# A change to a kernel

A Trainium2 kernel in Tile. Each change is traced through the code before it is run; then its result is given, and at the end why.

## The inputs

From the reference program:

~~~python
D_MODEL = 1024
BATCH = 1
SEQ = 256
DEPTH = 1
D_MIX = D_MODEL
D_CONV = D_MIX // 2
D_RET = D_MIX - D_CONV
N_RET_HEADS = 4
RET_HEAD_DIM = D_RET // N_RET_HEADS
CONV_WIDTH = 31
CHUNK = 128
D_FF = ((8 * D_MODEL // 3 + 255) // 256) * 256
D_PLE = 256
ROPE_BASE = 10000.0
EPS = 1e-6
D_IN = 2 * D_CONV + 4 * D_RET
DEPTH_2 = 2
GRID_W = 64
CTX_LEN = 256
N_MIXERS = 2
HEAD_DIM = 64
DA_HEADS = D_MODEL // (2 * HEAD_DIM)
NA_HEADS = D_MODEL // HEAD_DIM
NA_WIN_ROWS = 8
NA_WIN_COLS = 16
D_FF_2 = ((8 * D_MODEL + 3 * 256 - 1) // (3 * 256)) * 256
ROPE_THETA = 10000.0
Q_BLOCK = 128
_drawn_inputs = setup_inputs
def setup_inputs(seed=0):
    out = dict(first_inputs(seed))
    for name, value in second_inputs(seed + 1).items():
        if name != "x":
            out[name + "_2"] = value
    return out
def setup_inputs(seed=0):
    import zlib
    import numpy as np
    out = dict(_drawn_inputs(seed))
    spreads = {}
    factors = {'mix_pre_norm': 4.377,
     'conv_dw_b': 4.599,
     'conv_ln_w': 8.0,
     'conv_ln_b': 8.0,
     'mix_post_norm': 7.416,
     'ffn_pre_norm': 7.502,
     'ffn_post_norm': 8.0,
     'ple_post_norm': 8.0,
     'ada_b_2': 4.408,
     'norm_mix_2': 8.0,
     'norm_ffn_2': 5.067,
     'da_lambda_q1_2': 7.526,
     'da_lambda_k1_2': 8.0,
     'da_subln_2': 8.0,
     'na_rpb_2': 200.0,
     'norm_final_2': 23.274}
    for name, (base, spread) in spreads.items():
        noise = np.random.default_rng([zlib.crc32(name.encode()), seed]).standard_normal(out[name].shape)
        drawn = base * np.exp(spread * noise) if base else spread * noise
        out[name] = __import__('jax').numpy.asarray(drawn.astype(out[name].dtype))
    for name, factor in factors.items():
        out[name] = (out[name] * factor).astype(out[name].dtype)
    return out
~~~

## The kernel

This version passes the check below. Parts that the changes do not touch are left out, as marked.

~~~python
from contextlib import ExitStack, nullcontext
import concourse.bass as bass
import concourse.tile as tile
from concourse import mybir
from concourse._compat import with_exitstack
F32 = mybir.dt.float32
F32R = mybir.dt.float32r
AF = mybir.ActivationFunctionType
ALU = mybir.AluOpType
AX = mybir.AxisListType
PSUM = bass.MemoryType.PSUM
P = 128
D = 1024
KD = D // P
T = 256
FF = 2816
KF = FF // P
KH = KF // 2
NCONV = 31
EPS = 1e-6
ADA1 = 2
LAST = 5
DVE_TAPS = 31, 0, 0, 0
U4_ACT = 2
SB_AT = 1
XCAT = 2
FILLS = 6, 1, 5, 3, 1, 12, 1, 5, 99
WO_AT = {1: (0,), 2: (1, 2), 3: (3,), 4: (4,), 5: (5,), 6: (6,), 7: (7,)}
WIDE2 = 4
LAM_INIT = 0.2
NEG = -1.0e30
V_MIXPRE, V_MIXPOST, V_FFNPRE, V_FFNPOST, V_PLEPOST = 0, 8, 16, 24, 32
V_NMIX, V_NFFN, V_FINAL = 40, 56, 72
V_ADAB = 80
V_DWB, V_LNW, V_LNB, V_SUBLN, V_DWW = 176, 180, 184, 188, 189
V_MASK = V_DWW + 128
V_DWT = V_MASK + 32
V_ALL = V_DWT + 4 * NCONV
C_ID, C_AC, C_AS = 0, 128, 384
C_ALL = 640
R_C, R_S, R_DEC = 0, 256, 512
R_ALL = 512 + 1024
def f32(ap):
    return ap.bitcast(F32)
@with_exitstack
def body(ctx, tc, a):
    nc = tc.nc
    pe, act, dve, pool = nc.tensor, nc.scalar, nc.vector, nc.gpsimd
    const = ctx.enter_context(tc.tile_pool(name="const", bufs=1))
    resp = ctx.enter_context(tc.tile_pool(name="res", bufs=1))
    actp = ctx.enter_context(tc.tile_pool(name="act", bufs=1))
    wp = ctx.enter_context(tc.tile_pool(name="w", bufs=3))
    tmp = ctx.enter_context(tc.tile_pool(name="tmp", bufs=1))
    small = ctx.enter_context(tc.tile_pool(name="small", bufs=8))
    pmm = ctx.enter_context(tc.tile_pool(name="pmm", bufs=3, space=PSUM))
    pss = ctx.enter_context(tc.tile_pool(name="pss", bufs=2, space=PSUM))
    pst = ctx.enter_context(tc.tile_pool(name="pst", bufs=2, space=PSUM))
    pso = ctx.enter_context(tc.tile_pool(name="pso", bufs=1, space=PSUM))
    def bank(pool_, tag):
        return pool_.tile([P, 512], F32, tag=tag, name=tag)
    RINGS = {"x": 16, "q": 12, "pt": 4, "o": 8}
    def slot(ring, dt=F32):
        return actp.tile([P, 512], dt, tag=ring, name=ring, bufs=RINGS[ring])
    def ring(i):
        return "q" if i < 10 else "pt" if i < 14 else "o"
    def tmp1(tag="t1", bufs=4):
        return tmp.tile([P, 256], F32, tag=tag, name=tag, bufs=bufs)
    def tmp2(tag="t2", bufs=3):
        return tmp.tile([P, 512], F32, tag=tag, name=tag, bufs=bufs)
    h = [resp.tile([P, T], F32, name=f"h{k}") for k in range(KD)]
    hc2 = [resp.tile([P, 2 * T], F32, name=f"hc{k}") for k in range(KD // 2)]
    hc = [hc2[k // 2][:, (k % 2) * T:(k % 2 + 1) * T] for k in range(KD)]
    vec = const.tile([P, V_ALL], F32, name="vec")
    tab = const.tile([P, C_ALL], F32, name="tab")
    act.dma_start(out=vec[:, :8], in_=a["vec"][:, :8])
    act.dma_start(out=h[0], in_=a["x"][:, 0, :])
    ident = tab[:, C_ID:C_ID + P]
    ones = const.tile([P, P], F32, name="ones")
    dve.memset(ones, 1.0)
    first = small.tile([P, 1], F32, tag="first", name="first", bufs=1)
    act.activation(first, ones[:, 0:1], AF.Silu)
    def col(base, k=0):
        return vec[:, base + k:base + k + 1]
    last_load, last_conv = [None], [None, None]
    def load(src, n, tag="raw", bufs=4, after=None):
        raw = wp.tile([P, 1024], F32, tag=tag, name=tag, bufs=bufs)
        with tc.issue_after(after) if after is not None else nullcontext():
            dma = nc.sync.dma_start(out=raw[:, :n], in_=src)
        last_load[0] = dma.ins
        return raw
    def weights(src, sizes, raws=()):
        out, s = [], 0
        for n in sizes:
            hi = wp.tile([P, 1024], F32R, tag="hi", name="hi", bufs=5)
            lo = wp.tile([P, 1024], F32R, tag="lo", name="lo", bufs=5)
            raw = raws[len(out)] if raws else load(src[:, s:s + n], n)
            last_conv[:] = [act.copy(hi[:, :n], raw[:, :n]).ins,
                            dve.tensor_tensor(lo[:, :n], raw[:, :n], f32(hi[:, :n]), op=ALU.subtract).ins]
            out.append((hi, lo))
            s += n
        return out
    def per_k(parts, counts, cols):
        return [tuple(t[:, k * cols:(k + 1) * cols] for t in part) for part, n in zip(parts, counts) for k in range(n)]
    def w_blocks(src, raws=()):
        return [per_k([part], [KD], P) for part in weights(src, (1024, 1024), raws)]
    def w_wide(src):
        return per_k(weights(src, (1024, 1024)), (4, 4), T)
    def split(src, hi, lo):
        act.copy(hi, src)
        return dve.tensor_tensor(lo, src, f32(hi), op=ALU.subtract)
    def split_scaled(src, c, hi, lo):
        act.activation(hi, src, AF.Copy, scale=c)
        return dve.scalar_tensor_tensor(out=lo, in0=src, scalar=c, in1=f32(hi), op0=ALU.mult, op1=ALU.subtract)
    last_mm = [None]
    last_exp = [None]
    def both_free(mm):
        if last_exp[0] is not None:
            tc.add_manual_dep(mm.ins, last_exp[0].name, mybir.DependencyInfo(
                mybir.DependencyClass.NoSync, mybir.DependencyReason.DATA), reason="both banks")
    def mm3(out, w, xs, first=True, last=True):
        n = len(xs)
        for k in range(n):
            (wh, wl), (xh, xl) = w[k], xs[k]
            pe.matmul(out, wh, xh, start=first and k == 0, stop=False)
            pe.matmul(out, wh, xl, start=False, stop=False)
            last_mm[0] = pe.matmul(out, wl, xh, start=False, stop=last and k == n - 1).ins
    def mm3_wide(out, w, xs, first=True, last=True):
        n = len(xs)
        for k in range(n):
            (wh, wl), x = w[k], xs[k]
            end = last and k == n - 1
            if end:
                pe.matmul(out[:, :T], wl, x[:, :T], start=False, stop=False)
            last_mm[0] = pe.matmul(out, wh, x, start=first and k == 0, stop=end).ins
            if not end:
                last_mm[0] = pe.matmul(out[:, :T], wl, x[:, :T], start=False, stop=False).ins
    def halves(ps):
        t = tmp1()
        dve.tensor_reduce(out=t, in_=ps.rearrange("p (j t) -> p t j", j=2), axis=AX.X, op=ALU.add)
        return t
    def mm3_tok(out, w, xs, ts_, first=True, last=True):
        n = len(xs)
        for k in range(n):
            (wh, wl), (xh, xl) = w[k], xs[k]
            pe.matmul(out, xh[:, ts_], wh, start=first and k == 0, stop=False)
            pe.matmul(out, xh[:, ts_], wl, start=False, stop=False)
            last_mm[0] = pe.matmul(out, xl[:, ts_], wh, start=False, stop=last and k == n - 1).ins
    CS = (slice(0, P), slice(P, 2 * P))
    def behind(ins):
        return tc.issue_after(ins) if ins is not None else nullcontext()
    def part(xs, v):
        return [(xh[:, v * T:(v + 1) * T], xl[:, v * T:(v + 1) * T]) for xh, xl in xs]
    mhalf = const.tile([P, 4], F32, name="mhalf")
    dve.memset(mhalf, -0.5)
    def inv_sqrt(out, src, scale):
        n = out.shape[-1]
        dve.tensor_scalar(out=out, in0=src, scalar1=scale, scalar2=EPS, op0=ALU.mult, op1=ALU.add)
        pool.tensor_tensor(out, out, mhalf[:, :n], op=ALU.pow)
    class Stat:
        def __init__(self, n, of=1024):
            self.n, self.of, self.acc, self.left = n, of, None, of // P
        def add(self, src):
            n = self.n
            self.left -= 1
            if self.acc is None:
                self.acc = tmp1("acc", 3)
                act.activation(self.acc[:, :n], src, AF.Square)
                return
            sq = tmp1("sq", 2)
            self.last_sq = act.activation(sq[:, :n], src, AF.Square).ins
            if self.left:
                self.last_add = dve.tensor_tensor(self.acc[:, :n], self.acc[:, :n], sq[:, :n], op=ALU.add).ins
            else:
                self.last = sq
        def rstd(self, r=None, columns=False, keep=True, fill=None):
            nt = self.n // P
            ps = bank(pst, "t")
            for src in (self.acc, self.last):
                for t in range(nt):
                    mm = pe.matmul(ps[:, t:t + 1], src[:, t * P:(t + 1) * P], ones[:, 0:1],
                                   start=src is self.acc and t == 0, stop=src is self.last and t == nt - 1)
            if fill:
                fill[0](mm.ins)
            v = small.tile([P, 4], F32, tag="rv", name="rv", bufs=4)
            inv_sqrt(v[:, :nt], ps[:, :nt], 1.0 / self.of)
            pb = bank(pst, "t")
            for t in range(nt):
                mm = pe.matmul(pb[:, t * P:(t + 1) * P], v[:, t:t + 1].to_broadcast([P, P]), ident, start=True, stop=True)
            if fill:
                fill[1](mm.ins)
            if not keep:
                return pb
            if r is None:
                r = tmp1("rstd", 3)
            act.copy(r[:, :self.n], pb[:, :self.n])
            return (r, v) if columns else r
    sb = const.tile([P, 2, D], F32, name="sb")
    mod = [const.tile([P, 6, KD, 2], F32, name=f"mod{i}") for i in range(2)]
    def ada_finish(i, comp, t0, t1, src):
        m = mod[i][:, comp, t0:t1]
        b0 = V_ADAB + i * 48 + comp * 8
        dve.tensor_tensor(m, src, vec[:, b0 + t0:b0 + t1].unsqueeze(2).to_broadcast([P, t1 - t0, 2]), op=ALU.add)
        if comp in (1, 4):
            w0 = (V_NMIX if comp == 1 else V_NFFN) + i * 8
            dve.scalar_tensor_tensor(
                out=m, in0=m, scalar=1.0, in1=vec[:, w0 + t0:w0 + t1].unsqueeze(2).to_broadcast([P, t1 - t0, 2]),
                op0=ALU.add, op1=ALU.mult)
    def ada_dve(i, comp, after, tiles=range(KD), acc=None):
        if acc is None:
            acc = small.tile([P, KD, 2], F32, tag="adacc", name="adacc", bufs=2)
        for n in tiles:
            raw = load(a["ada"][(i * 6 + comp) * KD + n], 1024, "adaw", 2, after[0])
            for v in range(2):
                junk = tmp.tile([P, D], F32, tag="junk", name="junk", bufs=1)
                with tc.issue_after(after[1]):
                    dve.scalar_tensor_tensor(
                        out=junk, in0=raw, scalar=1.0, in1=sb[:, v], op0=ALU.mult, op1=ALU.mult, accum_out=acc[:, n, v:v + 1])
        if tiles[-1] < KD - 1:
            return acc
        ada_finish(i, comp, 0, KD, acc)
    def mcol(i, comp, k, v):
        return mod[i][:, comp, k, v:v + 1]
    ps = bank(pmm, "mm")
    xs = []
    for ks in ((0,), (1,), (2, 3), (4, 5), (6, 7)):
        raw = load(a["w_in"][0][:, ks[0] * T:(ks[-1] + 1) * T], len(ks) * T)
        for k in ks:
            if k:
                nc.sync.dma_start(out=h[k], in_=a["x"][:, k, :])
        (w,) = weights(None, (len(ks) * T,), [raw])
        for k in ks:
# ... lines 232 to 234 left out
            for j in range(2):
                c0 = (k - ks[0]) * T + j * P
                mm3(ps[:, j * T:(j + 1) * T], [tuple(z[:, c0:c0 + P] for z in w)], xs[-1:], k + j == 0, k == KD - 1 and j == 1)
    nc.sync.dma_start(out=vec[:, 8:], in_=a["vec"][:, 8:])
    def in_products(i):
        w = w_blocks(a["w_in"][i])
        ps = bank(pso, "o") if i == 3 else bank(pmm, "mm")
        for j in range(2):
            mm3(ps[:, j * T:(j + 1) * T], w[j], xs)
        return ps
    def times_r(ps):
        t = tmp2()
        dve.tensor_tensor(t.rearrange("p (j t) -> p j t", j=2), ps.rearrange("p (j t) -> p j t", j=2),
                          rx[:, :T].unsqueeze(1).to_broadcast([P, 2, T]), op=ALU.mult)
        return t
    PAD = NCONV - 1
    nc.sync.dma_start(out=tab, in_=a["tab"])
    st = Stat(T)
    with tc.issue_after(last_conv[0]), tc.issue_after(last_conv[1]):
        for k in range(KD):
            st.add(h[k])
# ... lines 256 to 259 left out
    for c in range(4):
        if c:
            ps = in_products(c)
        conv_pin = last_conv[1]
        gu = times_r(ps)
        sg = tmp1()
# ... lines 266 to 271 left out
        if nd < NCONV:
            cw = [slot("x") for _ in range(2)]
            with tc.issue_after(conv_pin):
                for i in range(nd // 16, 2):
                    d0 = V_DWW + c * 32 + i * 16
# ... lines 277 to 304 left out
    dve.tensor_tensor(sm, sm, conv_y[3], op=ALU.add)
    pm = bank(pst, "t")
    pe.matmul(pm[:, :T], ones, sm, start=True, stop=True)
    st = Stat(T, 512)
    for c in range(4):
        dve.scalar_tensor_tensor(out=conv_y[c], in0=pm[:, :T], scalar=-1.0 / 512, in1=conv_y[c], op0=ALU.mult, op1=ALU.add)
        st.add(conv_y[c])
    r = st.rstd(keep=False)
    for c in range(4):
        t = tmp1()
        dve.tensor_tensor(t, conv_y[c], r[:, :T], op=ALU.mult)
        act.activation(t, t, AF.Silu, scale=col(V_LNW, c), bias=col(V_LNB, c))
        s = slot("x", F32R)
        split(t, s[:, :T], s[:, T:])
        ys[c] = (s[:, :T], s[:, T:])
    rtab = [slot("pt") for _ in range(3)]
    with tc.issue_after(last_load[0]):
        for i in range(3):
            nc.sync.dma_start(out=rtab[i], in_=a["rtab"][:, i * 512:(i + 1) * 512])
    for o in (R_C, R_S):
        dve.tensor_tensor(rtab[0][:, o:o + T], rtab[0][:, o:o + T], rx[:, :T], op=ALU.mult)
    qk = []
    for hh in range(4):
        ps = in_products(4 + hh)
        if hh == SB_AT:
            with tc.issue_after(last_load[0]):
                nc.sync.dma_start(out=sb, in_=a["sb"])
            for v in range(2):
                act.activation(sb[:, v], sb[:, v], AF.Silu)
        sw = tmp2()
        act.copy(sw[0:64], ps[64:128])
        act.copy(sw[64:128], ps[0:64])
        s = slot("q")
        s3, p3, w3 = (z.rearrange("p (j t) -> p j t", j=2) for z in (s, ps, sw))
        rc = rtab[0][:, R_C:R_C + T].unsqueeze(1).to_broadcast([P, 2, T])
        rs = rtab[0][:, R_S:R_S + T].unsqueeze(1).to_broadcast([P, 2, T])
        dve.tensor_tensor(s3, p3, rc, op=ALU.mult)
        dve.tensor_tensor(w3, w3, rs, op=ALU.mult)
        dve.tensor_tensor(s, s, sw, op=ALU.add)
        qk.append(s)
    vt = [slot("q") for _ in range(2)]
    for c in range(2):
        w = w_wide(a["w_in"][8 + c])
        ps = bank(pmm, "mm")
        for j in range(2):
            mm3_tok(ps[:, j * T:(j + 1) * T], w, xs, CS[j])
        for j in range(2):
            act.activation(vt[j][:, c * T:(c + 1) * T], ps[:, j * T:(j + 1) * T], AF.Copy, scale=rcol[:, j:j + 1])
    with tc.issue_after(last_load[0]):
        for k in range(KD):
            nc.sync.dma_start(out=hc[k], in_=a["ctx"][:, k, :])
    pt = slot("x")
    nc.sync.dma_start(out=pt, in_=a["p"])
    ph, pl = slot("x", F32R), slot("x", F32R)
    split(pt, ph, pl)
    outs = []
    for hh in range(4):
        q, k = qk[hh][:, :T], qk[hh][:, T:]
        dec = rtab[1 + hh // 2][:, (hh % 2) * T:(hh % 2 + 1) * T]
        ps = bank(pss, "s")
        pe.matmul(ps[:, :T], k[:, :P], q, start=True, stop=True)
        pe.matmul(ps[:, T:T + P], k[:, P:], q[:, P:], start=True, stop=True)
        pT = tmp2()
        dve.tensor_tensor(pT[:, :T], ps[:, :T], dec, op=ALU.mult)
        dve.tensor_tensor(pT[:, T:T + P], ps[:, T:T + P], dec[:, :P], op=ALU.mult)
        i = hh % 2
        if i == 0:
            po2 = bank(pst, "t")
            o2 = slot("pt") if hh else slot("x")
        po, o = (z[:, i * T:(i + 1) * T] for z in (po2, o2))
        hs = slice(hh * P, (hh + 1) * P)
        pe.matmul(po[:, :P], pT[:, :P], vt[0][:, hs], start=True, stop=True)
        pe.matmul(po[:, P:T], pT[:, P:T], vt[0][:, hs], start=True, stop=False)
        pe.matmul(po[:, P:T], pT[:, T:T + P], vt[1][:, hs], start=False, stop=True)
        outs.append(o)
        if i == 0:
            continue
        v = small.tile([P, 4], F32, tag="rv", name="rv", bufs=4)
        for t in range(4):
            act.activation(o2[:, t * P:(t + 1) * P], po2[:, t * P:(t + 1) * P], AF.Square, accum_out=v[:, t:t + 1])
        inv_sqrt(v, v, 1.0 / 128)
        for t in range(4):
            act.activation(o2[:, t * P:(t + 1) * P], po2[:, t * P:(t + 1) * P], AF.Copy, scale=v[:, t:t + 1])
    gs = [slot("o") for _ in range(2)]
    for c in range(2):
        act.activation(gs[c], times_r(in_products(10 + c)), AF.Silu)
    in_ret = last_load[0], last_conv[1]
    w_pp = per_k(weights(a["w_pp"], (1024, 1024)), (8, 8), P)
    for hh in range(4):
        pt = bank(pst, "t")
        for t in range(2):
            pe.transpose(pt[:, t * P:(t + 1) * P], outs[hh][:, t * P:(t + 1) * P], ident)
        y = tmp1()
        dve.tensor_tensor(y, pt[:, :T], gs[hh // 2][:, (hh % 2) * T:(hh % 2 + 1) * T], op=ALU.mult)
        s = slot("x", F32R)
        split(y, s[:, :T], s[:, T:])
        ys[4 + hh] = (s[:, :T], s[:, T:])
    def post_norm(blocks, stat, ring, pre=None, fill=None):
        r = stat.rstd(keep=False, fill=fill)
        xs, st, done = [], Stat(T), []
        for k in range(KD):
            t = tmp1()
            with tc.issue_after(done[-2]) if k > 1 else nullcontext():
                dve.tensor_tensor(t, blocks[k], r[:, :T], op=ALU.mult)
            op = dve.tensor_tensor(h[k], h[k], t, op=ALU.add)
            s = slot(ring, F32R)
            if pre is None:
                op = split(h[k], s[:, :T], s[:, T:])
            else:
                op = split_scaled(h[k], col(pre, k), s[:, :T], s[:, T:])
                st.add(h[k])
            done.append(op.ins)
            xs.append((s[:, :T], s[:, T:]))
        return xs, st
    def out_proj(name, xs, base):
        st = Stat(T)
        blocks = []
        for c in range(4):
            w = w_blocks(a[name][c])
            ps = bank(pmm, "mm")
            s = slot("q")
            for j in range(2):
                o = ps[:, j * T:(j + 1) * T]
                mm3(o, w[j], xs)
            for j in range(2):
                st.add(ps[:, j * T:(j + 1) * T])
            for j in range(2):
                act.activation(s[:, j * T:(j + 1) * T], ps[:, j * T:(j + 1) * T], AF.Copy, scale=col(base, 2 * c + j))
                blocks.append(s[:, j * T:(j + 1) * T])
        return blocks, st
    px = [(ph[:, k * T:(k + 1) * T], pl[:, k * T:(k + 1) * T]) for k in range(2)]
    pp = []
    def pp_piece(ins):
        c = len(pp)
        ps = bank(pss, "s")
        with behind(ins):
            for j in range(2):
                n = 2 * c + j
                mm3(ps[:, j * T:(j + 1) * T], w_pp[2 * n:2 * n + 2], px)
        s = slot("pt")
        act.activation(s, ps, AF.Copy, scale=0.5)
        pp.append(s)
    blocks, st = out_proj("w_out", ys, V_MIXPOST)
    pp_piece(last_mm[0])
    xs, st_x = post_norm(blocks, st, "x", V_FFNPRE, (pp_piece, lambda ins: [pp_piece(ins) for _ in range(2)]))
    with tc.issue_after(st.last_sq), tc.issue_after(st.last_add):
        w_next = [w_blocks(a["ffn1"][j]) for j in range(2)]
    st = st_x
    rx = st.rstd()
    stc = Stat(T)
    for k in range(KD):
        stc.add(hc[k])
    rc_ = stc.rstd()
    fs = []
    for j in range(KF):
        w = w_next[j] if j < 2 else w_blocks(a["ffn1"][j])
        ps = bank(pmm, "mm")
        for i in range(2):
            mm3(ps[:, i * T:(i + 1) * T], w[i], xs)
        gu = tmp2()
        op = dve.tensor_tensor(
            gu.rearrange("p (j t) -> p j t", j=2), ps.rearrange("p (j t) -> p j t", j=2),
            rx[:, :T].unsqueeze(1).to_broadcast([P, 2, T]), op=ALU.mult)
        if j == 1:
            in_ffn = last_load[0], op.ins
        sg = tmp1()
        act.activation(sg, gu[:, :T], AF.Silu)
        dve.tensor_tensor(sg, sg, gu[:, T:], op=ALU.mult)
        s = slot("x" if ring(j) == "pt" else ring(j), F32R)
        split(sg, s[:, :T], s[:, T:])
        fs.append(s)
    def down(name, fs, epilogue, wide=False):
        for n in range(KD):
            ps = bank(pmm, "mm")
            for hf in range(2):
                w = per_k(weights(a[name][2 * n + hf], (6 * P, 5 * P)), (6, 5), P)
                xs = fs[hf * KH:(hf + 1) * KH]
                if not wide or n == KD - 1:
                    mm3(ps[:, :T], w, [(s[:, :T], s[:, T:]) for s in xs], first=hf == 0, last=hf == 1)
                else:
                    mm3_wide(ps, w, xs, first=hf == 0, last=hf == 1)
            epilogue(n, halves(ps) if wide and n < KD - 1 else ps[:, :T])
    last_lo = [None]
    def norm_mod(i, comp, xs, src, r, v, o):
        new = not xs
        for k in range(KD):
            if new:
                s = slot("x", F32R)
                xs.append((s[:, :T], s[:, T:]))
            t = tmp1()
            dve.scalar_tensor_tensor(out=t, in0=src[k], scalar=mcol(i, comp + 1, k, v), in1=r, op0=ALU.mult, op1=ALU.mult)
            sh = mcol(i, comp, k, v)
            hi, lo = xs[k][0][:, o:o + T], xs[k][1][:, o:o + T]
            act.activation(hi, t, AF.Identity, bias=sh)
            last_lo[0] = dve.scalar_tensor_tensor(out=lo, in0=t, scalar=sh, in1=f32(hi), op0=ALU.add, op1=ALU.subtract).ins
    def parts(ring="x"):
        tiles = [slot(ring, F32R) for _ in range(KD)]
        return [(s[:, :T], s[:, T:]) for s in tiles]
    st = Stat(T)
    blocks = []
    def ep(n, ps):
        if n == XCAT:
            ada_dve(0, 0, in_ret)
            ada_dve(0, 1, in_ret)
            norm_mod(0, 0, xc, hc, rc_[:, :T], 1, 0)
            for comp in (2, 4, 3):
                ada_dve(0, comp, in_ffn)
        st.add(ps)
        if n % 2 == 0:
            blocks.append(slot("x"))
        s = blocks[-1]
        act.activation(s[:, (n % 2) * T:(n % 2 + 1) * T], ps, AF.Copy, scale=col(V_FFNPOST, n))
    xc = []
    down("down1", fs, ep)
    early = [], [], [], []
    def quarters(c, i):
        open_ = []
        def run(n, ins):
            j, half = n // 2, n % 2
            if n == 0:
                src = a["wqkv0"][i * 4 + c]
                open_.append((bank(pss, "s"), w_wide(src) if i == 2 else w_blocks(src)))
            ps, w = open_[0]
            o = ps[:, j * T:(j + 1) * T]
            ks = slice(half * 4, half * 4 + 4)
            with behind(ins):
                if i == 2:
                    mm3_tok(o, w[ks], xc[ks], CS[j], half == 0, half == 1)
                else:
                    mm3(o, w[j][ks], xc[ks], half == 0, half == 1)
            if n == 3:
                s = slot("q")
                act.copy(s, ps)
                early[c].append(s)
        return [lambda ins, n=n: run(n, ins) for n in range(4)]
    steps = [f for c in range(3) for i in range(3) for f in quarters(c, i)]
    def fill(n):
        def run(ins):
            for _ in range(min(n, len(steps))):
                steps.pop(0)(ins)
        return run
    fill(FILLS[0])(None)
    xs, _ = post_norm([blocks[n // 2][:, (n % 2) * T:(n % 2 + 1) * T] for n in range(KD)], st, "o",
                      fill=(fill(FILLS[1]), fill(FILLS[2])))
    st = Stat(T)
    for c in range(4):
        w = w_blocks(a["w_pg"][c])
        ps = bank(pmm, "mm")
        for j in range(2):
            mm3(ps[:, j * T:(j + 1) * T], w[j], xs)
        e = pp[c]
        sg = tmp2()
        act.activation(sg, ps, AF.Tanh, scale=0.5)
        dve.scalar_tensor_tensor(out=e, in0=sg, scalar=1.0, in1=e, op0=ALU.add, op1=ALU.mult)
        for j in range(2):
            st.add(e[:, j * T:(j + 1) * T])
    fill(FILLS[3])(last_mm[0])
    r = st.rstd(keep=False, fill=(fill(FILLS[4]), fill(FILLS[5])))
    st = Stat(T)
    for k in range(KD):
        t = tmp1()
        e = pp[k // 2][:, (k % 2) * T:(k % 2 + 1) * T]
        dve.scalar_tensor_tensor(out=t, in0=e, scalar=col(V_PLEPOST, k), in1=r[:, :T], op0=ALU.mult, op1=ALU.mult)
        dve.tensor_tensor(h[k], h[k], t, op=ALU.add)
        st.add(h[k])
    r = st.rstd(keep=False, fill=(fill(FILLS[6]), fill(FILLS[7])))
    xl = parts()
    norm_mod(0, 0, xl, h, r[:, :T], 0, 0)
    lt = slot("pt")
    lam = lt[:, :T].rearrange("p (a b) -> p a b", a=4)
    nc.sync.dma_start(out=lam, in_=a["lam"])
    l2 = lt[:, T:T + P].rearrange("p (a b) -> p a b", a=2)
    dve.tensor_tensor(l2, lam[:, 0:2], lam[:, 2:4], op=ALU.mult)
    le = small.tile([P, 2], F32, tag="le", name="le", bufs=1)
    dve.tensor_reduce(out=le, in_=l2, axis=AX.X, op=ALU.add)
    act.activation(le, le, AF.Exp)
    nlam = const.tile([P, 1], F32, name="nlam")
    dve.tensor_tensor(nlam, le[:, 1:2], le[:, 0:1], op=ALU.subtract)
    dve.tensor_scalar(out=nlam, in0=nlam, scalar1=-LAM_INIT, scalar2=None, op0=ALU.add)
    sub8 = const.tile([P, 1], F32, name="sub8")
    dve.tensor_scalar(out=sub8, in0=col(V_SUBLN), scalar1=(1.0 - LAM_INIT) * 128 ** 0.5, scalar2=None, op0=ALU.mult)
    ac, as_ = tab[:, C_AC:C_AC + T], tab[:, C_AS:C_AS + T]
    SHUF = [(i + 16) % 32 for i in range(32)]
    last_mul = [None]
    def rope(s, ps):
        sh, t = tmp1("rp", 3), tmp1("rp", 3)
        dve.stream_shuffle(sh, ps, SHUF)
        dve.tensor_tensor(t, ps, ac, op=ALU.mult)
        dve.tensor_tensor(sh, sh, as_, op=ALU.mult)
        last_mul[0] = dve.tensor_tensor(s[:, :T], t, sh, op=ALU.add).ins
    late, last_pv = [], [None]
    def flush():
        for dst, on in late:
            with tc.issue_after(last_pv[0]):
                pe.transpose(dst, on, ident)
        late.clear()
    def da_unit(q, k, v, hh, ctx_q, qts, po_all, ats):
# ... lines 602 to 604 left out
        sc = small.tile([P, 16], F32, tag="sc", name="sc", bufs=8)
# ... lines 606 to 610 left out
        ps = [bank(pss, "s")[:, :nq * n] for _ in range(2)]
# ... lines 612 to 629 left out
        pool.tensor_scalar(out=sq, in0=sq, scalar1=128 * EPS, scalar2=None, op0=ALU.mult)
        last_exp[0] = dve.reciprocal(co, s1).ins
        dve.scalar_tensor_tensor(out=co, in0=s0, scalar=nlam, in1=co, op0=ALU.mult, op1=ALU.mult)
        for u in range(nq):
            us = slice(u * n, (u + 1) * n)
            dve.scalar_tensor_tensor(out=p[0][:, us], in0=p[1][:, us], scalar=co[:, u:u + 1], in1=p[0][:, us], op0=ALU.mult, op1=ALU.add)
        pt = bank(pst, "t")
        for j in range(nq * nk):
            pe.transpose(pt[:, j * P:(j + 1) * P], p[0][:, j * P:(j + 1) * P], ident)
        pT = slot("pt")
        act.copy(pT[:, :nq * n], pt[:, :nq * n])
        po = bank(pst, "t")
        for u in range(nq):
            for j in range(nk):
                kt = j + (2 if ctx_q else 0)
                vv = v[kt // 2][:, (kt % 2) * T + (hh % 2) * P:(kt % 2) * T + (hh % 2) * P + P]
                jj = u * nk + j
                mm = pe.matmul(po[:, u * P:(u + 1) * P], pT[:, jj * P:(jj + 1) * P], vv, start=j == 0, stop=j == nk - 1)
        last_pv[0] = mm.ins
        on = tmp.tile([P, 2 * P], F32, tag="on", name="on", bufs=2)
# ... lines 650 to 659 left out
    QK = [[[None] * 2 for _ in range(2)] for _ in range(4)]
    V = [[] for _ in range(4)]
    def qk_piece(c, grp, j):
        def run(ins):
            part_ = weights(a["wqkv0"][grp * 4 + c][:, j * 1024:(j + 1) * 1024], (1024,))
            ps = bank(pmm, "mm")
            with behind(ins):
                mm3(ps[:, :T], per_k(part_, [KD], P), xl)
            ring_ = "q" if (c, j) == (3, 1) else "o"
            raw, hi, lo = tmp2(), slot(ring_, F32R), slot(ring_, F32R)
            act.copy(raw[:, T:], early[c][grp][:, j * T:(j + 1) * T])
            rope(raw, ps[:, :T])
            if grp == 0:
                split_scaled(raw, 0.125, hi, lo)
            else:
                split(raw, hi, lo)
            QK[c][grp][j] = (hi, lo)
        return run
    open_v = [None]
    def v_piece(c, jj):
        def run(ins):
            if jj == 0:
                open_v[0] = bank(pmm, "mm"), w_wide(a["wqkv0"][8 + c])
            ps, w = open_v[0]
            with behind(ins):
                mm3_tok(ps[:, jj * T:(jj + 1) * T], w, xl, CS[jj])
            if jj == 1:
                s = slot("q")
                act.copy(s, ps)
                V[c] += [s, early[c][2]]
        return run
    open_e = [None]
    def early_piece(i, j):
        def run(ins):
            if j == 0:
                src = a["wqkv0"][i * 4 + 3]
                open_e[0] = bank(pmm, "mm"), w_wide(src) if i == 2 else w_blocks(src)
            ps, w = open_e[0]
            o = ps[:, j * T:(j + 1) * T]
            with behind(ins):
                if i == 2:
                    mm3_tok(o, w, xc, CS[j])
                else:
                    mm3(o, w[j], xc)
            if j == 1:
                s = slot("q")
                act.copy(s, ps)
                early[3].append(s)
        return run
    os_, raws = [], []
    def split_raws():
        for raw in raws:
            hi, lo = slot("x", F32R), slot("x", F32R)
            split(raw, hi, lo)
            os_.append((hi, lo))
        raws.clear()
    def da_heads(c, fill):
        def fill_in(u, ins):
            for f in fill.get(u, ()):
                f(ins)
        if c == 3:
            parts = [(slot("x", F32R), slot("x", F32R)) for _ in range(2)]
            u = 0
            for ctx_q in (False, True):
                po_all = bank(pso, "o")
                for i in range(2):
                    for qts in ((0, 1),) if ctx_q else ((0,), (1,)):
                        ins = da_unit(QK[c][0][i], QK[c][1][i], V[c], 2 * c + i, ctx_q, qts, po_all, [i * T + qt * P for qt in qts])
                        for qt in qts:
                            fill_in(u, ins)
                            u += 1
                flush()
                o = T if ctx_q else 0
                for i in range(2):
                    hi, lo = parts[i]
                    split_scaled(po_all[:, i * T:(i + 1) * T], sub8, hi[:, o:o + T], lo[:, o:o + T])
            os_.extend(parts)
            return
        for i in range(2):
            hh = 2 * c + i
            po_all = bank(pso, "o")
            for ctx_q in (False, True):
                for qts in ((0, 1),) if ctx_q else ((0,), (1,)):
                    ins = da_unit(QK[c][0][i], QK[c][1][i], V[c], hh, ctx_q, qts, po_all, [(T if ctx_q else 0) + qt * P for qt in qts])
                    for qt in qts:
                        fill_in(4 * i + 2 * ctx_q + qt, ins)
            flush()
            if c == 1 and i == 0:
                raw = slot("q")
                act.activation(raw, po_all, AF.Copy, scale=sub8)
                raws.append(raw)
                split_raws()
            elif c == 1:
                hi, lo = slot("x", F32R), slot("x", F32R)
                split_scaled(po_all, sub8, hi, lo)
                os_.append((hi, lo))
            else:
                raw = slot("q")
                act.activation(raw, po_all, AF.Copy, scale=sub8)
                raws.append(raw)
    for f in (qk_piece(0, 0, 0), qk_piece(0, 1, 0), fill(FILLS[8]), v_piece(0, 0), v_piece(0, 1)):
        f(None)
    for c in range(3):
        fill = {0: [qk_piece(c, 0, 1)], 1: [qk_piece(c, 1, 1)], 4: [qk_piece(c + 1, 0, 0)], 5: [qk_piece(c + 1, 1, 0)]}
        if c == 0:
            fill.update({2: [early_piece(0, 0)], 3: [early_piece(0, 1)], 6: [v_piece(1, 0)], 7: [v_piece(1, 1)]})
        elif c == 1:
            fill[0].append(early_piece(1, 0))
            fill[1].append(early_piece(1, 1))
            fill.update({2: [early_piece(2, 0)], 3: [early_piece(2, 1)], 6: [v_piece(2, 0)], 7: [v_piece(2, 1)]})
        else:
            fill.update({2: [qk_piece(3, 0, 1)], 3: [qk_piece(3, 1, 1)], 6: [v_piece(3, 0)], 7: [v_piece(3, 1)]})
        da_heads(c, fill)
    split_raws()
    def resid(i, comp, n, ps, v, st=None):
        x = (h, hc)[v][n]
        dve.scalar_tensor_tensor(out=x, in0=ps, scalar=mcol(i, comp, n, v), in1=x, op0=ALU.mult, op1=ALU.add)
        if st is not None:
            st[v].add(x)
    def down_half(comp, hf, fs, st, last=0, between=None):
        def ws(n):
            return per_k(weights(a["down0"][2 * n + hf], (6 * P, 5 * P)), (6, 5), P)
        for n in range(KD - last):
            ps = bank(pmm, "mm")
            mm3(ps, ws(n), fs)
            for v in range(2):
                resid(0, comp, n, ps[:, v * T:(v + 1) * T], v, st)
        for v in range(2):
            for n in range(KD - last, KD):
                ps = bank(pmm, "mm")
                mm3(ps[:, :T], ws(n), part(fs, v))
                resid(0, comp, n, ps[:, :T], v, st)
            if v == 0 and between:
                between()
    open_w = [None]
    def wo_piece(v, n):
        def run(ins):
            if n % 2 == 0:
                open_w[0] = weights(a["wo0a"][n // 2], (768, 768)), bank(pmm, "mm")
            ws, ps = open_w[0]
            o = ps[:, (n % 2) * T:(n % 2 + 1) * T]
            with behind(ins):
                mm3(o, per_k([ws[n % 2]], (6,), P), part(os_[:6], v))
            resid(0, 2, n, o, v)
        return run
    def wo_some(v, ns):
        def run(ins):
            for n in ns:
                wo_piece(v, n)(ins)
        return run
    da_heads(3, {u: [wo_piece(0, n) for n in ns] for u, ns in WO_AT.items()})
    sts = (Stat(T), Stat(T))
    w2 = per_k(weights(a["wo0b"], (1024, 1024)), (8, 8), P)
    xs = [(slot("x", F32R), slot("x", F32R)) for _ in range(KD)]
    def wo_rest(v):
        for n in range(KD):
            if n % 2 == 0:
                ps = bank(pss, "s") if v else bank(pmm, "mm")
            o = ps[:, (n % 2) * T:(n % 2 + 1) * T]
            mm3(o, w2[2 * n:2 * n + 2], part(os_[6:], v))
            resid(0, 2, n, o, v, sts)
    def ffn_norm(v, fill=None):
        norm_mod(0, 3, xs, (h, hc)[v], sts[v].rstd(keep=False, fill=fill)[:, :T], v, v * T)
    def ffn_first(v, ns):
        def run(ins):
            for n in ns:
                with behind(ins):
                    mm3(firsts[n][:, v * T:(v + 1) * T], w0[n], part(xs, v))
        return run
    wo_rest(0)
# ... lines 830 to 838 left out
    def swiglu_tile(jj, pg, pu):
        sg = tmp2()
        act.activation(sg, pg, AF.Silu)
        last_mul[0] = dve.tensor_tensor(sg, sg, pu, op=ALU.mult).ins
        hi, lo = slot(ring(jj), F32R), slot(ring(jj + 1), F32R)
        split(sg, hi, lo)
        return hi, lo
    for hf in range(2):
# ... lines 847 to 852 left out
        for j in range(j0, (hf + 1) * KH):
            w = w_blocks(a["gu0"][j])
            pg, pu = bank(pmm, "mm"), bank(pmm, "mm")
            mm3(pg, w[0], xs)
            mm3(pu, w[1], xs)
            fs.append(swiglu_tile(2 * (j - hf * KH), pg, pu))
            if j == 2:
                in_ffn = last_load[0], last_mul[0]
        if hf == 0:
            ada_dve(0, 5, in_ffn)
        else:
            for comp in range(ADA1):
                ada_dve(1, comp, in_ffn)
        if hf == 0:
            down_half(5, hf, fs, None)
    xs = [(slot("x", F32R), slot("x", F32R)) for _ in range(KD)]
    down_half(5, 1, fs, sts, LAST, lambda: norm_mod(1, 0, xs, h, sts[0].rstd(keep=False)[:, :T], 0, 0))
    norm_mod(1, 0, xs, hc, sts[1].rstd(keep=False)[:, :T], 1, T)
    for comp in range(ADA1, 6):
        ada_dve(1, comp, in_ffn)
    xl = [(x_[:, :T], y_[:, :T]) for x_, y_ in xs]
    os_ = []
    def na_scores(q, k, i, qt):
        (qh, ql), (kh, kl) = q, k
        qs = slice(i * T + qt * P, i * T + (qt + 1) * P)
        ps = [bank(pss, "s") for _ in range(2)]
        for n, (a_, b_) in enumerate(((qh, kh), (qh, kl), (ql, kh))):
            for jj in range(2):
                rows = slice(64 * jj, 64 * jj + 64)
                mm = pe.matmul(ps[jj], a_[rows, qs], b_[rows], start=n == 0, stop=n == 2)
                if n + jj == 0:
                    both_free(mm)
        return ps
    def na_softmax(ps, qt, bt):
        sc = small.tile([P, 16], F32, tag="sc", name="sc", bufs=8)
        b0 = 128 if qt == 0 else 0
        dve.tensor_tensor(ps[:, :T], ps[:, :T], bt[:, b0:b0 + T], op=ALU.add)
        dve.tensor_reduce(out=sc[:, 1:2], in_=ps, axis=AX.X, op=ALU.max, negate=True)
        e = tmp2("e", 3)
        act.activation(e, ps, AF.Exp, bias=sc[:, 1:2], accum_out=sc[:, 2:3])
        last_exp[0] = dve.reciprocal(sc[:, 3:4], sc[:, 2:3]).ins
        dve.tensor_scalar(out=e, in0=e, scalar1=sc[:, 3:4], scalar2=None, op0=ALU.mult)
        return e
    def na_heads(c, q, k, v):
        for i in range(2):
            pTs = [slot("pt") for _ in range(4)] if i == 0 else hc2
            bts = []
            for jj in range(2):
                bts.append(tmp2())
                nc.sync.dma_start(out=bts[jj][:, :384], in_=a["rpb"][4 * c + 2 * i + jj])
            for qt in range(2):
                ps = na_scores(q, k[i], i, qt)
                for jj in range(2):
                    e = na_softmax(ps[jj], qt, bts[jj])
                    pt = bank(pst, "t")
                    for j in range(4):
                        pe.transpose(pt[:, j * P:(j + 1) * P], e[:, j * P:(j + 1) * P], ident)
                    for j in range(2):
                        act.copy(pTs[2 * jj + j].rearrange("p (j t) -> p j t", j=2)[:, :, qt * P:(qt + 1) * P],
                                 pt[:, j * T:(j + 1) * T].rearrange("p (j t) -> p j t", j=2))
            po = bank(pso, "o")
            for kt in (3, 2, 1, 0):
                for jj in (1, 0):
# ... lines 916 to 918 left out
            s = slot("o", F32R)
            split(po[:, :T], s[:, :T], s[:, T:])
            os_.append((s[:, :T], s[:, T:]))
    for c in range(4):
        w = w_blocks(a["wqkv1"][c])
        ps = bank(pmm, "mm")
        for j in range(2):
            mm3(ps[:, j * T:(j + 1) * T], w[j], xl)
        q, k = (slot("q", F32R), slot("q", F32R)), []
        split_scaled(ps, 0.125, *q)
# ... lines 929 to 932 left out
        v = wp.tile([P, 1024], F32, tag="adaw", name="adaw", bufs=2)
        def v_products(j):
            for jj in range(2):
                tt = 2 * j + jj
                mm3_tok(pv[j][:, jj * T:(jj + 1) * T], wv, xs, slice(tt * P, (tt + 1) * P))
            act.copy(v[:, j * 512:(j + 1) * 512], pv[j])
        if c == 0:
            for i in range(2):
                for j in range(2):
                    mm3(pk[j][:, i * T:(i + 1) * T], wk[j], part(xs, i))
                v_products(i)
        for j in range(2):
            ps = pk[j]
            if c:
                mm3(ps, wk[j], xs)
            s = slot("q", F32R), slot("q", F32R)
            split(ps, *s)
            k.append(s)
        if c:
# ... lines 952 to 954 left out
    for c in range(4):
        ws = weights(a["wo1a"][c], (768, 768))
        ps = bank(pmm, "mm")
        for j in range(2):
            n = 2 * c + j
            o = ps[:, j * T:(j + 1) * T]
            mm3(o, per_k([ws[j]], (6,), P), os_[:6])
            resid(1, 2, n, o, 0)
    NE = T + 2
    sts = [Stat(T)]
    w2 = per_k(weights(a["wo1b"], (1024, 1024)), (8, 8), P)
    xs = []
    for n in range(KD):
        if n % 2 == 0:
            ps = bank(pmm, "mm")
        o = ps[:, (n % 2) * T:(n % 2 + 1) * T]
        mm3(o, w2[2 * n:2 * n + 2], os_[6:])
        resid(1, 2, n, o, 0, sts)
        hi, lo = slot("x", F32R), slot("x", F32R)
        sh = mcol(1, 3, n, 0).to_broadcast([P, 2])
        split(sh, hi[:, T:NE], lo[:, T:NE])
        split_scaled(h[n], mcol(1, 4, n, 0), hi[:, :T], lo[:, :T])
        xs.append((hi[:, :NE], lo[:, :NE]))
# ... lines 978 to 980 left out
    fs, xn = [], []
    homes = [slot("pt", F32R) for _ in range(4)]
    for i in range(2):
        t = wp.tile([P, 1024], F32R, tag="adaw", name="adaw", bufs=2)
        homes += [t[:, :512], t[:, 512:]]
    for j in range(KF):
        w = w_blocks(a["gu1"][j])
        if j < WIDE2:
            g, u = tmp2(), tmp2()
            for i, t in enumerate((g, u)):
                ps = bank(pss, "s") if i else bank(pmm, "mm")
                mm3(ps[:, :NE], w[i], xs)
                dve.tensor_tensor(t[:, :NE], ps[:, :NE], rext, op=ALU.mult)
            act.activation(g[:, :T], g[:, :T], AF.Silu, bias=g[:, T:T + 1])
            g = g[:, :T]
            dve.scalar_tensor_tensor(out=g, in0=u[:, :T], scalar=u[:, T:T + 1], in1=g, op0=ALU.add, op1=ALU.mult)
        else:
# ... lines 998 to 1002 left out
            dve.tensor_tensor(g, g, u, op=ALU.mult)
        s = slot("x" if ring(j) == "pt" else ring(j), F32R)
        split(g, s[:, :T], s[:, T:])
        fs.append(s)
        if j == 0:
# ... lines 1008 to 1011 left out
    def ep(n, ps):
        resid(1, 5, n, ps, 0, [st])
        if n % 2 == 0:
            outs.append(slot("x"))
        act.activation(outs[-1][:, (n % 2) * T:(n % 2 + 1) * T], h[n], AF.Copy, scale=col(V_FINAL, n))
# ... lines 1017 to 1021 left out
    for k in (5, 0, 6, 1, 7, 2, 3, 4):
# ... lines 1023 to 1026 left out
        else:
            dve.tensor_tensor(o, o, r[:, :T], op=ALU.mult)
            nc.sync.dma_start(out=a["out"][:, k, :], in_=o)
def arrays(inputs):
    import numpy as np
    g = {k: np.asarray(v) for k, v in inputs.items()}
    o = {}
    def feat(z):
        return np.ascontiguousarray(z.T.reshape(-1, P, z.shape[0]).transpose(1, 0, 2))
# ... lines 1036 to 1038 left out
    def chunks(w, blocks, wide=()):
        kt = w.shape[0] // P
        w4 = w.reshape(kt, P, -1, P)
        out = np.empty((len(blocks), P, kt * len(blocks[0]) * P), np.float32)
        for i, b in enumerate(blocks):
            out[i] = w4[:, :, b, :].transpose((1, 0, 2, 3) if i in wide else (1, 2, 0, 3)).reshape(P, -1)
        return out
    def pairs(n):
        return [[2 * i, 2 * i + 1] for i in range(n // 2)]
# ... lines 1048 to 1053 left out
    def down(w):
        return np.ascontiguousarray(
            w.reshape(2, KH, P, KD, P).transpose(3, 0, 2, 1, 4).reshape(2 * KD, P, KH * P))
# ... lines 1057 to 1071 left out
    def cols(z):
        return np.asarray(z, np.float32).reshape(-1, P).T
# ... lines 1074 to 1078 left out
    vec += [np.tile(0.5 * np.eye(32, dtype=np.float32), (4, 1))]
# ... lines 1080 to 1090 left out
    rel = np.arange(T)[None, :] - np.arange(P)[:, None]
    for hh in range(4):
        lg = np.log(1.0 - 2.0 ** (-5.0 - hh))
        rtab[:, R_DEC + hh * T:R_DEC + (hh + 1) * T] = np.where(rel >= 0, np.exp(lg * np.maximum(rel, 0)), 0.0) * 128 ** -0.5
    fa = (1.0 / (np.float32(10000.0) ** (np.arange(0, 32, 2, dtype=np.float32) / np.float32(32)))).astype(np.float32)
    t = np.arange(T)
# ... lines 1097 to 1114 left out
def kernel(**inputs):
# ... lines 1116 to 1118 left out
    ins = {k: np.ascontiguousarray(v) for k, v in arrays(inputs).items()}
    nc = bacc.Bacc("TRN2", target_bir_lowering=False, num_devices=1)
    aps = {n: nc.dram_tensor(n, v.shape, mybir.dt.from_np(v.dtype), kind="ExternalInput").ap() for n, v in ins.items()}
    aps["out"] = nc.dram_tensor("out", (P, KD, T), F32, kind="ExternalOutput").ap()
    with tile.TileContext(nc, schedule_with_timeline_sim=True) as tc:
        body(tc, aps)
    r = run_bass_kernel_spmd(nc, [ins], core_ids=[0])
# ... lines 1126 to 1128 left out
~~~

## The check

Each version is built for the chip and then run in the instruction-level simulator with its race detector on. The run must end, and the outputs must be finite and agree with the reference within bounds. A version can fail by a data race, a semaphore race, a deadlock, NaN or inf, wrong values, a read of memory that it has not written, or a refusal by the build. The simulator fills memory that was never written with NaN and refuses most reads of bytes that still belong to an earlier tile. Tile gives a tile its slot at its first write; tiles of one tag take their slots in the order in which the code first writes them, while other ready work may be reordered; a deadlock over slots is found when the kernel is built. The race detector takes semaphore waits and drains, with what follows from them, as order. Queue order serves between TensorE's matmuls and transposes, except in the row-tile case below; on another engine it does not order a compute instruction's write after an earlier compute instruction's read, whatever the distance. It also counts as data races, when nothing orders them, two engines on one PSUM bank and 32-partition quadrant, reads included; two matmuls from different row tiles of one tiling mode into one bank and quadrant; and two Pool instructions in which different Q7 cores both read or both write the same 16 partitions, the cores being counted from each operand's start partition. A wait on an engine's compute instruction covers its earlier compute instructions. Most reads of SBUF or PSUM bytes last written under another tensor's name are refused, padding included.

## Change 1, to the kernel above

~~~diff
--- before.py
+++ after.py
@@ -23,7 +23,9 @@
 DVE_TAPS = 31, 0, 0, 0
 U4_ACT = 2
 SB_AT = 1
+ADA3N = 4
 XCAT = 2
+ADA_OUT = 6
 FILLS = 6, 1, 5, 3, 1, 12, 1, 5, 99
 WO_AT = {1: (0,), 2: (1, 2), 3: (3,), 4: (4,), 5: (5,), 6: (6,), 7: (7,)}
 WIDE2 = 4
@@ -353,10 +355,6 @@
     with tc.issue_after(last_load[0]):
         for k in range(KD):
             nc.sync.dma_start(out=hc[k], in_=a["ctx"][:, k, :])
-    pt = slot("x")
-    nc.sync.dma_start(out=pt, in_=a["p"])
-    ph, pl = slot("x", F32R), slot("x", F32R)
-    split(pt, ph, pl)
     outs = []
     for hh in range(4):
         q, k = qk[hh][:, :T], qk[hh][:, T:]
@@ -369,7 +367,7 @@
         dve.tensor_tensor(pT[:, T:T + P], ps[:, T:T + P], dec[:, :P], op=ALU.mult)
         i = hh % 2
         if i == 0:
-            po2 = bank(pst, "t")
+            po2 = bank(pst, "t") if hh else bank(pso, "o")
             o2 = slot("pt") if hh else slot("x")
         po, o = (z[:, i * T:(i + 1) * T] for z in (po2, o2))
         hs = slice(hh * P, (hh + 1) * P)
@@ -388,7 +386,9 @@
     gs = [slot("o") for _ in range(2)]
     for c in range(2):
         act.activation(gs[c], times_r(in_products(10 + c)), AF.Silu)
-    in_ret = last_load[0], last_conv[1]
+    raw_p = slot("x")
+    with tc.issue_after(last_load[0]):
+        nc.sync.dma_start(out=raw_p, in_=a["p"])
     w_pp = per_k(weights(a["w_pp"], (1024, 1024)), (8, 8), P)
     for hh in range(4):
         pt = bank(pst, "t")
@@ -399,6 +399,8 @@
         s = slot("x", F32R)
         split(y, s[:, :T], s[:, T:])
         ys[4 + hh] = (s[:, :T], s[:, T:])
+    ph, pl = slot("x", F32R), slot("x", F32R)
+    in_out = last_load[0], split(raw_p, ph, pl).ins
     def post_norm(blocks, stat, ring, pre=None, fill=None):
         r = stat.rstd(keep=False, fill=fill)
         xs, st, done = [], Stat(T), []
@@ -423,9 +425,9 @@
             w = w_blocks(a[name][c])
             ps = bank(pmm, "mm")
             s = slot("q")
-            for j in range(2):
-                o = ps[:, j * T:(j + 1) * T]
-                mm3(o, w[j], xs)
+            for g in range(2):
+                for j in range(2):
+                    mm3(ps[:, j * T:(j + 1) * T], w[j][4 * g:4 * g + 4], xs[4 * g:4 * g + 4], g + j == 0, g + j == 2)
             for j in range(2):
                 st.add(ps[:, j * T:(j + 1) * T])
             for j in range(2):
@@ -445,6 +447,7 @@
         act.activation(s, ps, AF.Copy, scale=0.5)
         pp.append(s)
     blocks, st = out_proj("w_out", ys, V_MIXPOST)
+    acc0 = ada_dve(0, 0, in_out, range(ADA_OUT))
     pp_piece(last_mm[0])
     xs, st_x = post_norm(blocks, st, "x", V_FFNPRE, (pp_piece, lambda ins: [pp_piece(ins) for _ in range(2)]))
     with tc.issue_after(st.last_sq), tc.issue_after(st.last_add):
@@ -504,17 +507,18 @@
     blocks = []
     def ep(n, ps):
         if n == XCAT:
-            ada_dve(0, 0, in_ret)
-            ada_dve(0, 1, in_ret)
+            ada_dve(0, 0, in_ffn, range(ADA_OUT, KD), acc0)
+            ada_dve(0, 1, in_ffn)
             norm_mod(0, 0, xc, hc, rc_[:, :T], 1, 0)
-            for comp in (2, 4, 3):
+            for comp in (2, 4):
                 ada_dve(0, comp, in_ffn)
+            acc3.append(ada_dve(0, 3, (in_ffn[0], last_lo[0]), range(ADA3N)))
         st.add(ps)
         if n % 2 == 0:
             blocks.append(slot("x"))
         s = blocks[-1]
         act.activation(s[:, (n % 2) * T:(n % 2 + 1) * T], ps, AF.Copy, scale=col(V_FFNPOST, n))
-    xc = []
+    xc, acc3 = [], []
     down("down1", fs, ep)
     early = [], [], [], []
     def quarters(c, i):
@@ -757,12 +761,15 @@
                 raw = slot("q")
                 act.activation(raw, po_all, AF.Copy, scale=sub8)
                 raws.append(raw)
+    def ada_tile(n):
+        return lambda ins: ada_dve(0, 3, (last_load[0], last_exp[0]), [n], *acc3)
     for f in (qk_piece(0, 0, 0), qk_piece(0, 1, 0), fill(FILLS[8]), v_piece(0, 0), v_piece(0, 1)):
         f(None)
     for c in range(3):
         fill = {0: [qk_piece(c, 0, 1)], 1: [qk_piece(c, 1, 1)], 4: [qk_piece(c + 1, 0, 0)], 5: [qk_piece(c + 1, 1, 0)]}
         if c == 0:
-            fill.update({2: [early_piece(0, 0)], 3: [early_piece(0, 1)], 6: [v_piece(1, 0)], 7: [v_piece(1, 1)]})
+            fill.update({2: [early_piece(0, 0), ada_tile(4)], 3: [early_piece(0, 1), ada_tile(5)],
+                         6: [v_piece(1, 0), ada_tile(6)], 7: [v_piece(1, 1), ada_tile(7)]})
         elif c == 1:
             fill[0].append(early_piece(1, 0))
             fill[1].append(early_piece(1, 1))
~~~

### Trace

1. The hunks, in order.
 - Constants: `ADA3N = 4` and `ADA_OUT = 6` are new.
 - Retention setup: the load and split of `a["p"]` (three "x" tiles) is removed from before the retention loop.
 - Retention loop: `po2` for hh = 0 moves from `pst` "t" to `pso` "o".
 - After the gates: `in_ret` goes. `raw_p` (tag "x") is loaded behind `last_load[0]`.
 - After the `ys` splits: `ph, pl` are allocated and split, and `in_out` is formed.
 - `out_proj`: the products are interleaved by k-halves with one start per bank.
 - After `out_proj`: `acc0 = ada_dve(0, 0, in_out, range(6))`, on tags "adaw", "junk", "adacc".
 - `ep`: tiles 6 and 7 of component 0 are finished there, and component 3 computes only tiles 0 to 3.
 - `acc3` is a new list. `ada_tile(n)` adds tiles 4 to 7 inside `da_heads(0)`.

2. Constants. `range(6)[-1]` is 5, `range(6, 8)[-1]` is 7, `range(4)[-1]` is 3, `[n][-1]` is n. The test `tiles[-1] < KD - 1` returns the accumulator for 5, 3, 4, 5, 6 and finishes for 7.

3. Ring "x", 16 slots. Could the moved tiles close a circle? Taking `xs` as eight tiles (its allocation is left out), the old peak was 8 `xs` + 4 `ys` + 3 for p + `o2` = 16. In the new order `raw_p` is reached with 8 + 4 + 1 live, making 14. `ys[4]` and `ys[5]` make 16. `ys[6]` needs a released `xs`, whose last reader is `in_products(11)`, earlier in the code. `ph, pl` come next and take further freed `xs` slots. In `post_norm`, eight new "x" tiles stand beside `ph, pl`, with `ys` released by `out_proj`: 10 of 16. Every wait for a slot is on an accessor earlier in the code, so code order itself is a feasible schedule.

4. Who writes `raw_p` before its read? `nc.sync.dma_start(out=raw_p, in_=a["p"])` fills all 512 columns, and `split(raw_p, ph, pl)` reads them. The DMA and the split share one tile, so a semaphore lies between them. After the split itself, the first reader of `ph` and `pl` is `mm3` in `pp_piece`, after `out_proj`. No line printed between the old and new positions reads `px`, `ph` or `pl`; `px` is built after `out_proj` is defined.

5. `po2` in `pso`, one buffer. Who else holds "o"? `in_products(3)` took it in the convolution, and `times_r(ps)` there reads it; the left-out convolution lines cannot be seen. The next printed user is `po_all` in the heads. For hh = 0 and 1 six matmuls write the two halves. The `start=True` on `po[:, :P]` of hh = 1 clears bits over the whole bank, but the sums of hh = 0 are already complete and data is not cleared (the Trainium skill, PSUM page: bits, not data). The group at `po[:, P:T]` opens and closes without a start between. The Square and Copy reads follow in code, and same-bank accesses by two engines in one tensor are serialized. All 512 columns are written before they are read.

6. `pst` "t" for hh = 2: one allocation instead of two in the loop. Only fewer waits result.

7. `in_out = last_load[0], split(raw_p, ph, pl).ins`. Is each element on the right engine? The first is the second `w_pp` load, on SP. `split` returns the `dve.tensor_tensor`, on DVE. In `ada_dve` the first pins the SP load and the second pins the DVE products. Both precede the pinned instructions, so no backward edge appears. The printed uses of `in_ret` were the two `ada_dve` calls in `ep`; both now pass `in_ffn`.

8. `out_proj`. Bank of 512 columns, j = 0 on 0:256, j = 1 on 256:512.
 - g = 0, j = 0: `g + j == 0`, first matmul start=True clears the bank's bits and writes; 11 more add.
 - g = 0, j = 1: start=False. Bits of 256:512 are clear, so the first matmul overwrites and the rest add.
 - g = 1, j = 0: start=False, bits set, adds k = 4 to 7. No stop.
 - g = 1, j = 1: adds; `g + j == 2` gives stop on the last.
 Does the second group wipe the first? Only one start exists, which is the idiom the Trainium skill's PSUM page gives for two groups open in one bank on disjoint columns. The missing stop on j = 0 has no effect on the bits; the page says last_mm behaves as 0x0.

9. Does PE order keep the start first? All 48 matmuls are full 128-row, one-bank writes on TensorE, and matmuls run in program order. Could the scheduler swap g = 0, j = 1 ahead of the start? The bank-level tracking orders same-bank writes of one tensor, so the traced order holds. The slices `w[j][4 * g:4 * g + 4]` and `xs[4 * g:4 * g + 4]` each give 4 entries; `mm3` loops n = 4. `ys` needs to be a list for the slice; its creation is left out and no printed line contradicts it.

10. Readers of that bank. `st.add(ps[:, :T])` on ACT depends by bank on the last PE write, so ACT does not read while g = 1, j = 1 writes. Weight tiles: `w_pp` holds 2 of 5 "hi" and "lo", one chunk holds 2, and the next chunk's second pair waits for the earlier chunk's matmuls, as those are earlier in code.

11. `ada_dve(0, 0, in_out, range(6))`. `sb` must be loaded and activated: `nc.sync.dma_start(out=sb, ...)` and the two Silu calls occur at hh == 1 of the q/k loop, earlier. Six loads rotate over 2 "adaw" slots; load 2 waits for the two products on load 0, which need only `sb`, `junk` and the accumulator. Neither needs anything later on SP.

12. "adacc", two slots. `acc0` takes A. Component 1 takes B while A is finished by tiles 6 and 7. Component 2, then 4, then 3 each follow a finished one. `acc3[0]` stays open until the heads; no other "adacc" tile is first written until component 5. Columns written: acc0 n = 0..5, then 6, 7; `ada_finish(0, 0, 0, KD, acc)` reads 16 columns, all written.

13. Component 3. The argument list `(0, 3, (last_load[0], last_exp[0]), [n], *acc3)` unpacks exactly one tile into `acc`, since `ep` appends only at n == 2. Which units run? i = 0: u = 0, 1, then 2 and 3 for the context pair; i = 1: 4 to 7. So tiles 4, 5, 6, 7 run once each, in order, and 7 finishes with all 16 columns present. `last_exp[0]` is the DVE reciprocal of an already traced unit, so not None. `last_lo[0]` was set by `norm_mod(0, 0, xc, ...)` a few lines before.

14. Is `mod` component 3 read before that finish? The first printed reader is `norm_mod(0, 3, ...)` in `ffn_norm`, after all heads. `wo_piece` reads component 2 and `ffn_norm` component 4 as well, both finished in `ep`. Component 0 and 1 are finished just before `norm_mod(0, 0, xc...)`.

15. Operands. The added DVE products read SBUF fp32 tiles from partition 0 and write SBUF; no Pool instruction is added. No tag or buffer count grows, so no space question arises.

16. Weighing. No step shows a broken order, an unwritten read or a slot circle. The riskiest new access is the interleaved accumulation in `out_proj`, closed by `g + j == 0` as the only start in the bank. Next is the long-lived `acc3` tile, closed by the two-slot count. Left-out lines (the type of `ys`, another use of `in_ret`) are the residual risk. The forecast is that the version passes.

Verdict before the run: it passes the check (chance of passing: 90 in 100).

### Result

The version passed the check.

## Why change 1 passed

A near version read memory that it had not written, or went out of bounds:

~~~text
RuntimeError: Attempt to read data for sbuf tensor mod0_108 (id: 24) accessed memory that's uninitialized
~~~

From that version to this one:

~~~diff
--- before.py
+++ after.py
@@ -762,4 +762,6 @@
                 act.activation(raw, po_all, AF.Copy, scale=sub8)
                 raws.append(raw)
+    def ada_tile(n):
+        return lambda ins: ada_dve(0, 3, (last_load[0], last_exp[0]), [n], *acc3)
     for f in (qk_piece(0, 0, 0), qk_piece(0, 1, 0), fill(FILLS[8]), v_piece(0, 0), v_piece(0, 1)):
         f(None)
@@ -767,5 +769,6 @@
         fill = {0: [qk_piece(c, 0, 1)], 1: [qk_piece(c, 1, 1)], 4: [qk_piece(c + 1, 0, 0)], 5: [qk_piece(c + 1, 1, 0)]}
         if c == 0:
-            fill.update({2: [early_piece(0, 0)], 3: [early_piece(0, 1)], 6: [v_piece(1, 0)], 7: [v_piece(1, 1)]})
+            fill.update({2: [early_piece(0, 0), ada_tile(4)], 3: [early_piece(0, 1), ada_tile(5)],
+                         6: [v_piece(1, 0), ada_tile(6)], 7: [v_piece(1, 1), ada_tile(7)]})
         elif c == 1:
             fill[0].append(early_piece(1, 0))
~~~

The easiest place to break is modulation component 3. `ada_dve` ends with `if tiles[-1] < KD - 1: return acc`, so `ada_dve(0, 3, (in_ffn[0], last_lo[0]), range(ADA3N))` sums tiles 0 to 3 and returns before `ada_finish`. At that point nothing has written the component 3 part of `mod0`.

The near version has this partial call but lacks `ada_tile` and its four entries in `fill`. The last tile index reached is then 3 and `ada_finish` never runs for component 3. The first printed reader is `norm_mod(0, 3, ...)` in `ffn_norm`, through `sh = mcol(i, comp, k, v)`. The message names `mod0_108` as uninitialized; that this `mcol` read is the one caught is likely, since the message gives no instruction.

In the passing version `ada_tile(4)`, `ada_tile(5)`, `ada_tile(6)` and `ada_tile(7)` sit at units 2, 3, 6 and 7 of `da_heads(0, ...)`. Each unit is reached once, `*acc3` passes the same accumulator, and index 7 falls through to `ada_finish(i, comp, 0, KD, acc)`. All 16 accumulator columns are written by then, and the heads come before `ffn_norm`. The deciding rule comes from the code's early return, and the message confirms it.

The interleaved `out_proj` is sound by the Trainium skill's PSUM page: only the first matmul in the bank starts, and the two groups use disjoint columns.

On a chip. No chip run of this version is shown, and a pass in the simulator leaves that open.

The trace in hindsight. The forecast was right. Steps 2, 13 and 14 decide it: the early return for every list not ending at 7, one run of each tile 4 to 7, and the finish ahead of `norm_mod(0, 3, ...)`. Step 12 adds that two "adacc" slots suffice while `acc3` stays open. Step 9 holds, as queue order: Tile's bank-level tracking orders two engines on one bank with a wait, while two TensorE accesses in one tile get queue order only, in traced order, so the start's matmul stands first in the TensorE queue. Step 3 is wrong that `ys[6]` needs a released `xs`: `o2` of hh = 0 and 1 is an "x" tile whose last reads are the transposes of hh = 0 and 1, so its slot can serve. The slip in step 3 does not change the forecast. Step 16 put the `out_proj` accumulation first as the riskiest access and the `acc3` tile second; the near run shows a fault only in the latter. Steps 3 and 9 rested on left-out lines for the allocation of `xs` and the type of `ys`, and step 5 on the left-out convolution lines; the pass settles these doubts for the simulator.

To carry over. When a computation that finishes only on its last index is split into pieces spread over a later loop, check that the last piece is scheduled exactly once, on the same accumulator, and before the first reader of the finished result.
